# A change to a kernel

A Trainium2 kernel in raw Bass. Each change is traced through the code before it is run; then its result is given, and at the end why.

## The inputs

From the reference program:

~~~python
D_MODEL = 2048
BATCH = 1
SEQ = 128
DEPTH = 1
DEC_BATCH = 1
DEC_SEQ = 256
PAST_LEN = 128
GRID_W = 64
D_MIX = D_MODEL
D_A = D_MIX // 2
D_B = D_MIX - D_A
HEAD_A = 64
H_A = D_A // HEAD_A
CHUNK = 128
H_B = 8
HEAD_B = D_B // H_B
LORA_W = 64
LORA_A = 64
N_SHIFT = 4 * D_A + 2 * LORA_W + 2 * LORA_A
P_IN = N_SHIFT + 2 * D_B
PK_HEADS = 8
D_KEY = 256
HALF_KEY = D_KEY // 2
N_KEYS = 128
N_EXPERTS = N_KEYS * N_KEYS
TOPK = 16
TOKEN_BLOCK = 128
EPS = 1e-6
GN_EPS = 64e-5
kernel_name = "hybrid_rwkv7_chunkgmlp_peer_diffusion_step"
F32 = jnp.float32
_drawn_inputs = setup_inputs
def setup_inputs(seed: int = 0) -> dict:
    key = jax.random.key(seed)
    ks = jax.random.split(key, 40)
    nrm = lambda i, shape, s: jax.random.normal(ks[i], shape, F32) * s
    D = D_MODEL
    return {
        'x_prompt': nrm(0, (BATCH, SEQ, D), 1.0),
        'x_sample': nrm(1, (DEC_BATCH, DEC_SEQ, D), 1.0),
        'c': nrm(2, (DEC_BATCH, D), 1.0),
        'state_fwd': nrm(3, (DEC_BATCH, DEPTH, H_A, HEAD_A, HEAD_A), 0.5),
        'state_bwd': nrm(4, (DEC_BATCH, DEPTH, H_A, HEAD_A, HEAD_A), 0.5),
        'c_ctx': nrm(5, (D,), 1.0),
        'w_ada': nrm(6, (DEPTH, D, 6 * D), 0.5 * D ** -0.5),
        'b_ada': nrm(7, (DEPTH, 6 * D), 0.02),
        'g_pre1': 1.0 + nrm(8, (DEPTH, D), 0.02),
        'g_post1': 1.0 + nrm(9, (DEPTH, D), 0.02),
        'g_pre2': 1.0 + nrm(10, (DEPTH, D), 0.02),
        'g_post2': 1.0 + nrm(11, (DEPTH, D), 0.02),
        'w_in': nrm(12, (DEPTH, D, P_IN), D ** -0.5),
        'mu_shift': jax.random.uniform(ks[13], (DEPTH, N_SHIFT), F32),
        'w0': nrm(14, (DEPTH, 2, D_A), 0.5),
        'w2': nrm(15, (DEPTH, 2, LORA_W, D_A), 0.1),
        'a0': nrm(16, (DEPTH, 2, D_A), 0.3),
        'a2': nrm(17, (DEPTH, 2, LORA_A, D_A), 0.5 * LORA_A ** -0.5),
        'k_k': 0.85 + nrm(18, (DEPTH, D_A), 0.05),
        'k_a': 1.0 + nrm(19, (DEPTH, D_A), 0.05),
        'r_k': nrm(20, (DEPTH, H_A, HEAD_A), 0.1),
        'ln_x_w': 1.0 + nrm(21, (DEPTH, D_A), 0.02),
        'ln_x_b': nrm(22, (DEPTH, D_A), 0.02),
        'ln_v_w': 1.0 + nrm(23, (DEPTH, D_B), 0.02),
        'ln_v_b': nrm(24, (DEPTH, D_B), 0.02),
        'w_s': nrm(25, (DEPTH, H_B, CHUNK, CHUNK), CHUNK ** -0.5),
        'b_s': 1.0 + nrm(26, (DEPTH, H_B, CHUNK), 0.02),
        'w_out': nrm(27, (DEPTH, D_MIX, D), D_MIX ** -0.5),
        'w_query': nrm(28, (DEPTH, D, PK_HEADS * D_KEY), D ** -0.5),
        'sub_keys': nrm(29, (DEPTH, 2, PK_HEADS, N_KEYS, HALF_KEY), HALF_KEY ** -0.5),
        'expert_u': nrm(30, (DEPTH, N_EXPERTS, D), D ** -0.5),
        'expert_v': nrm(31, (DEPTH, N_EXPERTS, D), D ** -0.5),
    }
def setup_inputs(seed=0):
    import zlib
    import numpy as np
    out = dict(_drawn_inputs(seed))
    spreads = {}
    factors = {'state_fwd': 4.32,
     'state_bwd': 3.625,
     'g_post2': 8.0,
     'ln_x_w': 3.137,
     'ln_x_b': 3.403,
     'ln_v_w': 3.161,
     'ln_v_b': 3.412,
     'b_s': 3.206}
    for name, (base, spread) in spreads.items():
        noise = np.random.default_rng([zlib.crc32(name.encode()), seed]).standard_normal(out[name].shape)
        drawn = base * np.exp(spread * noise) if base else spread * noise
        out[name] = jnp.asarray(drawn.astype(out[name].dtype))
    for name, factor in factors.items():
        out[name] = (out[name] * factor).astype(out[name].dtype)
    return out
~~~

## The kernel

This version passes the check below. Parts that the changes do not touch are left out, as marked.

~~~python
from contextlib import ExitStack
import numpy as np
import concourse.bass as bass
from concourse import mybir
F32 = mybir.dt.float32
F32R = mybir.dt.float32r
U32 = mybir.dt.uint32
I32 = mybir.dt.int32
ALU = mybir.AluOpType
ACT = mybir.ActivationFunctionType
AX = mybir.AxisListType
P = 128
D = 2048
KD = D // P
CTX, LAT = 128, 256
T = CTX + LAT
# ... lines 17 to 22 left out
PAIRS = DA // P
# ... lines 24 to 27 left out
TOPK = 16
NK = 128
SLOTS = PKH * TOPK
# ... lines 31 to 72 left out
    def __init__(self, sem, start=0):
        self.sem, self.v = sem, start
class Chain:
    def __init__(self, eng, tally, it=None, per=0):
        self.eng, self.t, self.it, self.per, self.n = eng, tally, it, per, 0
    def at(self, n):
# ... lines 79 to 84 left out
    def wait(self, n=None):
        self.eng.wait_ge(self.t.sem, self.at(self.n if n is None else n))
# ... lines 87 to 100 left out
    def wait(self, eng, it, n):
        assert 1 <= n <= self.per, (n, self.per)
        eng.wait_ge(self.t.sem, it * self.per + self.t.v + n)
# ... lines 104 to 107 left out
def build_program(nc, x_t, c_t, cols_in, tables_in, spread_in, w_ada, w_in, w2a2, w_s, b_s, state_t, w_out, w_query,
                  keys_t, expert_u, expert_v, u_rows, y_out, state_out):
    ctx = ExitStack()
    def sem(name, start=0):
# ... lines 112 to 114 left out
    with ctx:
        ps = ctx.enter_context(nc.psum_tensor("ps", [P, 8, 512], F32))
# ... lines 117 to 119 left out
        mod = sb(ctx, "mod", [P, 96, 2])
# ... lines 121 to 123 left out
        def table(name):
            n = TABLE_NAMES.index(name)
            return tab[:, n, :] if n < NTAB else scan_tab[:, n - NTAB, :]
# ... lines 127 to 151 left out
        class Stream:
# ... lines 153 to 160 left out
            def first(self, sp, weights):
# ... lines 162 to 170 left out
            def high(self, act, it, n):
# ... lines 172 to 176 left out
                nc.scalar.activation(self.parts[n % len(self.parts)][0], self.raw[u], ACT.Copy).then_inc(hi_ready.sem, 1)
# ... lines 178 to 203 left out
            def two_drains(self, eng, parts, split, drains):
                first, both = parts[0] // RING, (parts[0] + parts[1]) // RING
                for start, end, drain in ((0, first, drains[0]), (first, both - 1, drains[1])):
# ... lines 207 to 228 left out
        ADA_FRONT = 32
        ada_used, ada_out, ada_turned = sem("ada_used"), sem("ada_out"), sem("ada_turned")
        ctx_modulated = sem("ctx_modulated")
        def ada_block(pe, c, w, bank, at, first=True, last=True):
            for k in range(KD):
                group = slice(32 * (k % 4), 32 * (k % 4) + 32)
                done = pe.matmul(ps[group, bank, at:at + P], c[:, k, :], w[:, k, :],
                                 start=(first and k < 4), stop=(last and k >= KD - 4))
            done.then_inc(ada_used.sem, 1)
# ... lines 238 to 250 left out
        class Modulate:
# ... lines 252 to 255 left out
            def vector(self, dve):
# ... lines 257 to 261 left out
                def context(k):
                    dve.wait_ge(dve_to_act.sem, dve_to_act.v + k + 1)
                    nc.vector.tensor_scalar(dst[:, k, 0:CTX], dst[:, k, 0:CTX], mod[:, self.scale_at + k, 0:1],
                                            mod[:, self.shift_at + k, 0:1], ALU.mult, ALU.add).then_inc(ctx_modulated.sem, 1)
# ... lines 266 to 274 left out
            def scalar(self, act):
                dst = self.dst
                ch = Chain(act, act_chain)
                for k in range(KD):
# ... lines 279 to 283 left out
                    nc.scalar.activation(hhi[:, k, :], dst[:, k, :], ACT.Copy).then_inc(act_to_dve.sem, 1)
# ... lines 285 to 289 left out
        with ExitStack() as s_scope, nc.Block() as block:
# ... lines 291 to 308 left out
            NADA = 6
# ... lines 310 to 312 left out
            at = NADA * KD * P
# ... lines 314 to 319 left out
            def _(sp):
# ... lines 321 to 323 left out
                for n in range(ADA_FRONT):
# ... lines 325 to 328 left out
                    if n >= NADA:
                        sp.wait_ge(ada_used.sem, n - NADA + 1)
# ... lines 331 to 338 left out
            def _(pe):
                pe.sem_inc(product_ready.sem, CREDIT)
                def turn(n):
                    block = FRONT_ORDER[n]
                    pe.wait_ge(ada_out.sem, n + 1)
                    pe.matmul(ps[:, SUM_BANK[part_of[n // 2]], 2 * block:2 * block + 2], ada_rows[:, n % 2, :],
                              table("pick")[:, 0:2], start=True, stop=True).then_inc(ada_turned.sem, 1)
# ... lines 346 to 358 left out
                for n in range(ADA_FRONT):
                    pe.wait_ge(ada_in[n % NADA].sem, 16 * (n // NADA + 1))
                    if n >= 2:
                        pe.wait_ge(ada_out.sem, n - 1)
# ... lines 363 to 384 left out
            def _(act):
# ... lines 386 to 394 left out
                def modulate(k):
# ... lines 396 to 401 left out
                    nc.scalar.activation(hhi[:, k, :], hf[:, k, :], ACT.Copy).then_inc(act_to_dve.sem, 1)
                for n in range(ADA_FRONT):
                    act.wait_ge(ada_used.sem, n + 1)
                    if n >= 2:
                        act.wait_ge(ada_turned.sem, n - 1)
                    nc.scalar.activation(ada_rows[:, n % 2, :], ps[:, 2 + n % 2, 0:P], ACT.Copy).then_inc(ada_out.sem, 1)
# ... lines 408 to 419 left out
                def drain_shift(it, u):
# ... lines 421 to 426 left out
                    nc.scalar.activation(grid[:, u, 1:GRID_H + 1, 1:GRID_W + 1],
                                         ps[:, u, CTX:T].rearrange("p (h w) -> p h w", w=GRID_W),
                                         ACT.Copy).then_inc(bank_free.sem, 1)
# ... lines 430 to 435 left out
            def _(dve):
# ... lines 437 to 455 left out
                def finish(part):
                    a, end = part_of.index(part), PART_ENDS[part]
                    size = end - a
                    dve.wait_ge(ada_turned.sem, 2 * end)
                    for first in (a, KD + a):
                        m = mod[:, first:first + size, :]
                        ch.done(nc.vector.tensor_tensor(
                            m, ps[:, SUM_BANK[part], 2 * first:2 * (first + size)].rearrange("p (j s) -> p j s", s=2),
                            col("b_ada", first, size).rearrange("p (j o) -> p j o", o=1).to_broadcast([P, size, 2]), ALU.add))
# ... lines 465 to 474 left out
                for k in range(KD):
                    first = part_of.index(part_of[k])
                    if k == first:
                        finish(part_of[k])
                    dve.wait_ge(dve_to_act.sem, dve_to_act.v + k + 1)
                    nc.vector.tensor_scalar(hf[:, k, 0:CTX], hf[:, k, 0:CTX], mod[:, KD + k, 0:1],
                                            mod[:, k, 0:1], ALU.mult, ALU.add).then_inc(ctx_modulated.sem, 1)
                    if k >= first + 2:
                        low(k - 2)
                    if k + 1 == PART_ENDS[part_of[k]]:
                        for i in range(max(first, k - 1), k + 1):
# ... lines 486 to 510 left out
            for r in range(NADA):
                ada_in[r].v = 16 * len(range(r, ADA_FRONT, NADA))
# ... lines 513 to 516 left out
        ada_buf = [x[:, :, :].rearrange("p k t -> p (k t)")[:, r * KD * P:(r + 1) * KD * P].rearrange("p (k c) -> p k c", k=KD)
                   for r in range(3)]
        mod_landed = raw_landed[RING:RING + 3]
        c32_ready, ada_kept = sem("c32_ready"), sem("ada_kept")
# ... lines 521 to 538 left out
        gates_in, gates = signal("gates_in", 4), signal("gates", 4)
# ... lines 540 to 543 left out
        def zb(first, it):
            return z[:, bass.ds(it + first, 1), :].rearrange("p o t -> p (o t)")
        def colr(name, it, more=0):
            return cols[:, bass.ds(it + (COLS[name][0] + more), 1)]
        def front_sums(pe, it, n, banks=(6, 7)):
            if n == 0:
                pe.wait_ge(lora_landed.sem, it * 16 + 16)
            if n >= 2:
                gates.wait(pe, it, n - 1)
            r = slice(64 * (n // 2), 64 * (n // 2) + 64)
            gates_in.inc(pe.matmul(ps[:, banks[n % 2], 0:T], lora[r, n % 2, :], z[r, (Z_LW, Z_LA)[n % 2], :], start=True, stop=True))
        def front_gates(act, it, d, banks=(6, 7)):
            gates_in.wait(act, it, 2 * d + 1)
            gates.inc(nc.scalar.activation(sg[d][:, :], ps[:, banks[0], 0:T], ACT.Sigmoid, bias=colr("w0", it, PAIRS * d)))
            gates_in.wait(act, it, 2 * d + 2)
            gates.inc(nc.scalar.activation(aa[d][:, :], ps[:, banks[1], 0:T], ACT.Sigmoid, bias=colr("a0", it, PAIRS * d)))
# ... lines 560 to 566 left out
        def front_step(dve, it, n):
            d = n // 4 if n < 8 else (n - 8) // 5
            fc = Chain(dve, front_chain, it, FRONT)
            if n < 8:
                k = n % 4
                fc.n = 7 * d + (0, 3, 4, 7)[k]
                if k == 0:
                    gates.wait(dve, it, 2 * d + 1)
                    if d:
                        fc.wait(7)
                    for i in range(TILES):
                        c = slice(i * P, (i + 1) * P)
                        fc.done(nc.vector.tensor_tensor_scan(cum[:, c], table("ones"), sg[d][:, c], 0.0, ALU.mult, ALU.add))
# ... lines 580 to 590 left out
            else:
                k = (n - 8) % 5
                fc.n = 14 + 3 * d + k
                if k == 0:
                    gates.wait(dve, it, 2 * d + 2)
# ... lines 596 to 609 left out
        with ExitStack() as c_scope, nc.Block() as block:
# ... lines 611 to 625 left out
            def _(sp):
# ... lines 627 to 630 left out
                for r in range(3):
                    sp.dma_start(ada_buf[r], w_ada[ADA_FRONT + r]).then_inc(mod_landed[r].sem, 16)
            @block.tensor
            def _(pe):
                for j in range(HB):
                    last = pe.matmul(ps[:, 0, 0:T], table("mean_db"), vz[:, j, :], start=(j == 0), stop=(j == HB - 1))
                last.then_inc(pe_to_dve.sem, 1)
                for j in range(PAIRS):
                    pe.wait_ge(squared.sem, j + 1)
                    last = pe.matmul(ps[0:16, 6, 0:T], table("heads16")[:, 16 * j:16 * j + 16], norm[:, j, :],
                                     start=(j == 0), stop=(j == PAIRS - 1))
                last.then_inc(squares_sum.sem, 1)
                for j in range(HB):
                    pe.wait_ge(act_to_pe.sem, act_to_pe.v + j // 2 + 1)
                    last = pe.matmul(ps[:, 1, 0:T], table("mean_db"), wide[:, j, :], start=(j == 0), stop=(j == HB - 1))
                last.then_inc(pe_to_act.sem, 1)
                pe.wait_ge(loads.sem, loads.v + 48)
                def turn(j):
# ... lines 649 to 652 left out
                    for c in range(TILES):
                        last = pe.transpose(ps[:, 2 + u, c * P:(c + 1) * P], vn[:, u, c * P:(c + 1) * P], table("ident"))
# ... lines 655 to 686 left out
            def _(act):
# ... lines 688 to 703 left out
                def copy(j):
# ... lines 705 to 707 left out
                    nc.scalar.activation(vt[:, j % RING, :], ps[:, 2 + j % RING, 0:T], ACT.Copy).then_inc(vt_ready.sem, 1)
# ... lines 709 to 773 left out
        with ExitStack() as d_scope, nc.Block() as block:
            def buf(name, shape):
                return sb(d_scope, name, shape)
            GR = 4
# ... lines 778 to 783 left out
            G = buf("G", [P, GR, TILES, 4, P])
            free = wide[:, :, :].rearrange("p b t -> p (b t)").rearrange("p (n g a t) -> p n g a t", n=2, g=GR, a=TILES)
            tn = free[:, 0]
            spare = wide[:, :, :].rearrange("p b t -> p (b t)")[:, GR * TILES * P:].rearrange("p (d a s t) -> p d a s t", d=2, a=TILES, s=2)
            kr_of = [[buf(f"kr{d}", [P, TILES, 2, P]) for d in range(2)], [spare[:, d] for d in range(2)]]
            xl = z[:, Z_VG:Z_VG + HB, :].rearrange("p b t -> p (b t)").rearrange("p (n g a t) -> p n g a t", n=2, g=GR, a=TILES)
            tt = buf("tt", [P, GR, TILES, P])
# ... lines 791 to 794 left out
            sa_ = [buf(f"sa{d}", [P, TILES, 2, HEAD]) for d in range(2)]
            s0 = [buf(f"s0_{d}", [P, 2, P]) for d in range(2)]
# ... lines 797 to 803 stand in the diff
            NL = len(LEVELS)
            y_copied, state_stored = sem("y_copied"), sem("state_stored")
# ... lines 806 to 811 left out
            xl_reset = sem("xl_reset")
            turned, tn_ready = signal("tn_turned", GR), signal("tn_ready", GR)
            xs_, xm = signal("x_products", NL * GR), signal("x_masked", NL * GR)
            tps, tadds = signal("t_products", (NL - 1) * GR), signal("t_added", (NL - 1) * GR)
            tt_products, tt_ready = signal("tt_products", NL * GR), signal("tt_ready", NL * GR)
# ... lines 817 to 823 left out
            every = [v_copied, gates_in, gates, centred, factors, multiplied, halves, operands, bonus_in,
                     bonus_sum, bonus_used, scores, scores_masked, init_ready, init_ready_dve, turned, tn_ready, xs_, xm, tps, tadds, tt_products,
                     tt_ready, toks, toks_ready, starts, rhs_in, rhs_ready, solved, solved_ready, state_sum,
# ... lines 827 to 833 stand in the diff
                return t.rearrange("p (a n s b) -> p a n s b", n=HEAD // b, s=2, b=b)[:, :, :, 1 - g // 2, :]
            def whole(t, g):
# ... lines 836 to 839 left out
            def _(sp):
# ... lines 841 to 843 left out
                def load_ada(j):
                    if j < PER_PAIR * PAIRS:
                        sp.wait_ge(ada_used.sem, ADA_FRONT + j - 2)
                        sp.dma_start(ada_buf[j % 3], w_ada[ADA_FRONT + j]).then_inc(mod_landed[j % 3].sem, 16)
                def one(it, front):
# ... lines 849 to 853 left out
                    for j in range(3, PER_PAIR + 2):
                        load_ada(PER_PAIR * it + j)
# ... lines 856 to 858 left out
                    load_ada(PER_PAIR * it + PER_PAIR + 2)
# ... lines 860 to 865 left out
            def _(pool):
                nc.gpsimd.memset(c48[:, :, :], 0.0).then_inc(c32_ready.sem, 1)
                pool.wait_ge(c32_ready.sem, 1)
                nc.gpsimd.tensor_copy(c48[:, :, 16:18], csil[:, :, :]).then_inc(c32_ready.sem, 1)
                eye = tab[:, TABLE_NAMES.index("ident"):TABLE_NAMES.index("ident") + 1, :].to_broadcast([P, GR * TILES, P])
                for n in range(2):
                    nc.gpsimd.tensor_copy(xl[:, n].rearrange("p g a t -> p (g a) t"), eye).then_inc(xl_reset.sem, GR)
                for it in range(PAIRS):
                    v_copied.inc(nc.gpsimd.tensor_copy(vs[:, :], zb(Z_V, it)))
                    ch = Chain(pool, pool_chain, it, 2)
                    for g in range(2):
# ... lines 877 to 879 left out
                        e = tab[:, TABLE_NAMES.index("ident"):TABLE_NAMES.index("ident") + 1, :].to_broadcast([P, TILES, P])
                        ch.link(nc.gpsimd.tensor_tensor(tt[:, g], G[:, g, :, 0, :], m, ALU.mult))
                        init_ready.inc(nc.gpsimd.tensor_tensor(tt[:, g], tt[:, g], e, ALU.add))
                    for lv, b in enumerate(LEVELS):
                        for g in range(GR):
                            tt_products.wait(pool, it, lv * GR + g + 1)
                            nc.gpsimd.tensor_copy(early(whole(xl[:, lv % 2], g), g, b),
                                                  early(table("ident"), g, b).to_broadcast([P, TILES, HEAD // b, b])
                                                  ).then_inc(xl_reset.sem, 1)
                    bonus_used.wait(pool, it, 1)
                    nc.gpsimd.tensor_scalar(zb(Z_K, it), zb(Z_K, it), colr("ln_x_b", it), None, ALU.add)
# ... lines 891 to 904 stand in the diff
                        toks.wait(act, it, 2 + d)
                        toks_ready.inc(nc.scalar.activation(btok[d][:, :, :, :].rearrange("p a b c -> p (a b c)"),
                                                            ps[:, 1 + d, :], ACT.Copy))
                def keep_values(it):
# ... lines 909 to 914 stand in the diff
                    if more:
                        operands.wait(act, it, 2)
                        halves.wait(act, it, 2)
# ... lines 918 to 925 stand in the diff
                            if n == 0:
                                front_gates(act, it + 1, 1)
# ... lines 928 to 930 left out
                    for turn, w in ((0, 2), (2, 1)):
                        n = 0 if turn == 0 else 1
                        for d in range(2):
                            rhs_in.wait(act, it, 2 * n + d + 1)
                            rhs_ready.inc(nc.scalar.activation(rs[d][:, 0:w], ps[:, 0 + d, 0:P * w].rearrange("p (a h v) -> p a h v", a=w, h=2), ACT.Copy))
                        if turn == 0:
                            ada_sums(it)
                        for d in range(2):
                            solved.wait(act, it, 2 * n + d + 1)
                            solved_ready.inc(nc.scalar.activation(sa_[d][:, turn:turn + w],
                                                                  ps[:, 2 + d, 0:P * w].rearrange("p (a h v) -> p a h v", a=w, h=2), ACT.Copy))
                    if not more:
# ... lines 943 to 946 left out
                    nc.scalar.activation(zb(Z_R, it), ps[:, 5, 0:T], ACT.Copy).then_inc(y_copied.sem, 1)
# ... lines 948 to 956 left out
            def _(dve):
# ... lines 958 to 975 left out
                def one(it, more, behind):
# ... lines 977 to 985 left out
                    for g in (2, 3):
                        scores_masked.wait(dve, it, 9 + g)
                        ch.link(nc.vector.tensor_tensor(tt[:, g], G[:, g, :, 0, :], scan_tables("two1").to_broadcast([P, TILES, P]), ALU.mult))
                        init_ready_dve.inc(nc.vector.tensor_tensor(
                            tt[:, g], tt[:, g], table("ident").rearrange("p (o t) -> p o t", o=1).to_broadcast([P, TILES, P]), ALU.add))
                    def state_starts():
                        dve.wait_ge(state_landed.sem, it * 16 + 16)
                        halves.wait(dve, it, 2)
                        for d in range(2):
                            f, l = TURN[d][1], TURN[d][2]
                            starts.inc(nc.vector.scalar_tensor_tensor(
                                out=s0[d][:, 0, :].rearrange("p (h v) -> p h v", h=2), in0=s_in[:, d:d + 1, :].to_broadcast([P, 2, HEAD]),
                                scalar=half[d][:, f:f + 1], in1=table("head_sum").rearrange("p (h v) -> p h v", h=2),
# ... lines 999 to 1003 left out
                    for lv, b in enumerate(LEVELS):
                        for g in range(GR):
                            xs_.wait(dve, it, lv * GR + g + 1)
                            dve.wait_ge(xl_reset.sem, it * (NL * GR) + lv * GR + g + 1)
                            mask = scan_tables(f"half{g // 2}_{b}")[:, 0, :]
                            xm.inc(nc.vector.tensor_tensor(
                                early(whole(xl[:, lv % 2], g), g, b), dense(ps[:, g % 2, 0:TILES * HEAD], b),
                                early(mask, g, b).to_broadcast([P, TILES, HEAD // b, b]), ALU.mult))
                        if lv == NL - 1:
                            break
                        for g in range(GR):
                            n = lv * GR + g
# ... lines 1016 to 1025 left out
                    for d in range(2):
# ... lines 1027 to 1033 left out
                        starts.inc(nc.vector.scalar_tensor_tensor(out=s0[d][:, 1, :], in0=stm[d][:, :], scalar=half2[d][:, 0:1],
                                                                  in1=table("head_sum"), op0=ALU.mult, op1=ALU.mult))
# ... lines 1036 to 1042 left out
                dve_chain.v += 9 * PAIRS
            @block.tensor
# ... lines 1045 to 1060 stand in the diff
                    for i in range(TILES):
                        last = pe.transpose(ps[:, 0, i * P:(i + 1) * P], vs[:, i * P:(i + 1) * P], table("ident"))
                    toks.inc(last)
                def turn_factors(it, d):
                    multiplied.wait(pe, it, 2 * d + 2)
                    for j in range(2):
                        c = slice(TURN[d][j] * P, (TURN[d][j] + 1) * P)
                        pe.transpose(ps[:, 1 + d, 2 * j * P:(2 * j + 1) * P], bq[d][:, c], table("ident"))
                        last = pe.transpose(ps[:, 1 + d, (2 * j + 1) * P:(2 * j + 2) * P], kq[d][:, c], table("ident"))
                    toks.inc(last)
                def one(it, more):
                    kr = kr_of[it % 2]
                    gates.wait(pe, it, 4)
                    for n in range(2 * TILES):
                        d, tile = n // TILES, n % TILES
                        c = slice(tile * P, (tile + 1) * P)
                        if tile == 0:
                            operands.wait(pe, it, d + 1)
# ... lines 1079 to 1084 stand in the diff
                                m = kr[d][heads[hh], tile, :, :].rearrange("p a t -> p (a t)")
                                last = pe.matmul(ps[:, 4 + 2 * ((n + 1) % 2) + hh, b * 2 * P:(b + 1) * 2 * P], src[d][heads[hh], c], m,
# ... lines 1087 to 1089 left out
                    def turn_first(g):
# ... lines 1091 to 1093 left out
                            init_ready_dve.wait(pe, it, g - 1)
                        for i in range(TILES):
# ... lines 1096 to 1101 stand in the diff
                    if more:
                        front_sums(pe, it + 1, 0)
                        front_sums(pe, it + 1, 1)
                    last_y = [None]
                    def y_of(tile):
                        if tile:
                            for d in range(2):
                                pe.matmul(ps[:, 5, tile * P:(tile + 1) * P], s0[d][:, TURN[d].index(tile) - 1, :], kr[d][:, tile, 1, :],
                                          start=(d == 0), stop=False)
                        out = [ps[heads[hh], 5, tile * P:(tile + 1) * P] for hh in range(2)]
                        for d in range(2):
                            turn = TURN[d].index(tile)
# ... lines 1114 to 1119 left out
                    def x_product(lv, g):
                        b = LEVELS[lv]
                        if lv * GR + g >= 2:
                            xm.wait(pe, it, lv * GR + g - 1)
                        if lv == 0:
# ... lines 1125 to 1127 left out
                                last = pe.matmul(ps[rows_, g % 2, i * HEAD:(i + 1) * HEAD].rearrange("p (n b) -> p n b", b=b),
                                                 G[:, g, i, 0, rows_], early(tn[:, g, i], g, b)[:, 0], start=True, stop=True)
# ... lines 1130 to 1135 stand in the diff
                    x_product(0, 2)
                    x_product(0, 3)
                    if more:
                        front_sums(pe, it + 1, 2)
                        front_sums(pe, it + 1, 3)
# ... lines 1141 to 1148 stand in the diff
                            if lv < NL - 1:
                                if m >= 2:
                                    tadds.wait(pe, it, m - 1)
                                for i in range(TILES):
                                    for rows_ in heads:
                                        last = pe.matmul(ps[rows_, 2 + g % 2, i * HEAD:(i + 1) * HEAD].rearrange("p (n b) -> p n b", b=b),
                                                         tt[:, g, i, rows_], early(xl[:, lv % 2, g, i], g, b)[:, 0], start=True, stop=True)
# ... lines 1156 to 1158 left out
                            for i in range(TILES):
                                for rows_ in heads:
                                    last = pe.matmul(ps[rows_, 4 + g % 2, i * HEAD:(i + 1) * HEAD].rearrange("p (n b) -> p n b", b=b),
                                                     xl[:, lv % 2, g, i, rows_], late(tt[:, g, i], g, b)[:, 0], start=True, stop=True)
                            tt_products.inc(last)
# ... lines 1164 to 1171 stand in the diff
                            if more:
# ... lines 1173 to 1179 stand in the diff
                        for d in range(2):
                            starts.wait(pe, it, 2 * n + d + 1)
# ... lines 1182 to 1193 left out
                        tt_ready.wait(pe, it, NL * GR)
                        for d in range(2):
                            rhs_ready.wait(pe, it, 2 * n + d + 1)
                            for j in range(w):
                                for hh in range(2):
                                    for rows_ in heads:
                                        last = pe.matmul(ps[rows_, 2 + d, (2 * j + hh) * HEAD:(2 * j + hh + 1) * HEAD],
                                                         tt[:, 2 * d + hh, TURN[d][turn + j], rows_], rs[d][:, j, hh, :],
# ... lines 1202 to 1208 stand in the diff
                                    tile = TURN[d][j]
                                    out = ps[:, 6 + d, j * P:(j + 1) * P]
# ... lines 1211 to 1236 left out
        def add_to_residual(branch, squares):
# ... lines 1238 to 1241 left out
            with nc.Block() as block:
# ... lines 1243 to 1268 left out
                def _(pe):
                    for k in range(KD):
                        pe.wait_ge(act_to_pe.sem, act_to_pe.v + 1 + k)
                        last = pe.matmul(ps[:, 7, 0:T], table("mean_d"), squares[:, k, :], start=(k == 0), stop=(k == KD - 1))
# ... lines 1273 to 1287 left out
        def query_high(act, n):
            act.wait_ge(w_landed[n].sem, 16)
            nc.scalar.activation(whi[:, n], raw[:, n], ACT.Copy).then_inc(w_high.sem, 1)
# ... lines 1291 to 1295 left out
        with ExitStack() as n_scope, nc.Block() as block:
# ... lines 1297 to 1306 left out
            def _(sp):
                sp.dma_start(spread[:, :], spread_in).then_inc(loads.sem, 16)
                st.first(sp, w_out)
# ... lines 1310 to 1317 left out
            def _(pe):
                for j in range(PAIRS):
                    pe.matmul(ps[:, j, 0:T], table("head_mean"), z[:, j, :], start=True, stop=True).then_inc(gn_mean.sem, 1)
                for j in range(PAIRS):
                    pe.wait_ge(squared.sem, squared.v + j + 1)
                    last = pe.matmul(ps[0:16, 0, 0:T], table("heads16")[:, 16 * j:16 * j + 16], z[:, Z_V + j, :],
# ... lines 1324 to 1347 left out
                pe.matmul(ps[:, 7, 0:T], table("mean_d"), square_sum, start=True, stop=False)
                pe.wait_ge(squared_out.sem, squared_out.v + KD)
                pe.matmul(ps[:, 7, 0:T], table("mean_d"), z[:, Z_U + KD - 1, :], start=False, stop=True).then_inc(pe_to_act.sem, 1)
# ... lines 1351 to 1356 left out
            def _(act):
# ... lines 1358 to 1363 left out
                nc.scalar.activation(hhi[:, PAIRS:KD, :], z[:, Z_U:Z_U + HB, :], ACT.Copy).then_inc(y_high.sem, 1)
                for n in range(RING):
                    st.high(act, 0, n)
                for j in range(PAIRS):
                    act.wait_ge(y_ready.sem, j + 1)
                    nc.scalar.activation(hhi[:, j, :], z[:, j, :], ACT.Copy).then_inc(y_high.sem, 1)
# ... lines 1370 to 1374 left out
                def gated_out(it, u):
                    o = flat(z[:, bass.ds(it * RING + u + OUT_AT, 1), :])
                    nc.scalar.activation(o[:, 0:CTX], ps[:, u, 0:CTX], ACT.Copy,
                                         scale=mod[:, bass.ds(it * RING + u + 32, 1), 0:1].rearrange("p o s -> p (o s)"))
                    nc.scalar.activation(o[:, CTX:T], ps[:, u, CTX:T], ACT.Copy,
                                         scale=mod[:, bass.ds(it * RING + u + 32, 1), 1:2].rearrange("p o s -> p (o s)")
# ... lines 1381 to 1395 left out
            def _(dve):
# ... lines 1397 to 1423 left out
                for j in range(PAIRS - 3, PAIRS):
                    low(j)
                dve.wait_ge(y_split.sem, PAIRS + 1)
                nc.vector.memset(square_sum, 0.0).then_inc(sq_added.sem, 1)
                ch = Chain(dve, dve_chain)
                dve.wait_ge(ada_kept.sem, PAIRS)
                finish_modulation(ch, ADA_FRONT, 96, mod[:, ADA_FRONT:96, :])
                dve.sem_inc(out_gates.sem, 1)
                ch.close()
                def add_square(it, u):
                    dve.wait_ge(squared_out.sem, it * RING + squared_out.v + u + 1)
# ... lines 1435 to 1470 left out
        assert EARLY_DOTS + sum(SCAT_DOTS) + REST == SLOTS and EARLY_DOTS <= TOPK
        TURN_OF = 12
        TURNS = (REST - 4) // TURN_OF
        assert REST == TURNS * TURN_OF + 4 and M_SCAT % 2 == 0 and M_REST % 2 == 0
# ... lines 1475 to 1479 left out
        gates = sb(ctx, "gates", [P, TILES, SLOTS])
        halves_at = sb(ctx, "halves_at", [P, 2 * TILES * SLOTS])
        first, second = [halves_at[:, n * TILES * SLOTS:(n + 1) * TILES * SLOTS].rearrange("p (t s) -> p t s", t=TILES) for n in range(2)]
        slot = halves_at[:, 0:3 * LAT].rearrange("p (a t) -> p a t", a=3)
# ... lines 1484 to 1490 left out
        def carve(frees, *shape):
# ... lines 1492 to 1494 left out
            assert frees[0] <= 16384
# ... lines 1496 to 1568 left out
        def high_of(act, m):
            act.wait_ge(w_landed[raw_at(m)].sem, landings(m))
            act.wait_ge(prod.sem, m - 1)
            nc.scalar.activation(whi[:, m % 2], u_raw[raw_at(m)], ACT.Copy).then_inc(w_high.sem, 1)
        def up_product(pe, r, bank):
            for k in range(KD):
                moving_hi, moving_lo = hhi[:, k, CTX:T], hlo[:, k, CTX:T]
                pe.matmul(bank, whi[:, r, k, :], moving_hi, start=(k == 0), stop=False)
                pe.matmul(bank, whi[:, r, k, :], moving_lo, start=False, stop=False)
                last = pe.matmul(bank, wlo[:, r, k, :], moving_hi, start=False, stop=(k == KD - 1))
# ... lines 1579 to 1582 left out
        with nc.Block() as block:
            @block.sync
            def _(sp):
# ... lines 1586 to 1636 left out
                def groups(r, at):
                    sp.dma_start(gate_in[:, r].rearrange("p e t -> p (e t)"),
                                 gate_table[:, bass.ds(at, 2), :].rearrange("p e t -> p (e t)")).then_inc(gate_landed[r].sem, 16)
                    sp.dma_start(act_in[:, r].rearrange("p e t -> p (e t)"),
                                 act_table[:, bass.ds(at, 2), :].rearrange("p e t -> p (e t)")).then_inc(gate_landed[r].sem, 16)
# ... lines 1642 to 1661 left out
            def _(act):
# ... lines 1663 to 1668 left out
                for h in range(PKH):
                    m = h * PER_HEAD
                    for n in range(2):
                        act.wait_ge(prod.sem, m + n + 1)
                        nc.scalar.activation(qs[:, n, :], ps[:, n, 0:T], ACT.Copy).then_inc(q_out.sem, 1)
                        high_of(act, m + n + 2)
                    if h == 0:
                        for j in range(4):
                            act.wait_ge(ht_turned.sem, j + 1)
                            nc.scalar.activation(htok[:, j * 512:(j + 1) * 512], ps[:, (6, 3)[j % 2], :], ACT.Copy
# ... lines 1679 to 1681 left out
                    for n in range(2):
# ... lines 1683 to 1685 left out
                        nc.scalar.activation(score[:, n, :, :].rearrange("p t k -> p (t k)"), ps[:, 4 + n, 0:T], ACT.Copy
# ... lines 1687 to 1689 left out
                def gate_quad(q):
                    act.wait_ge(fa_mask.sem, q + 1)
                    for t in range(4):
                        f = fa[:, (4 * q) % 8 + t, :]
                        nc.scalar.activation(f, f, ACT.Copy, scale=slot[:, 0, 4 * q + t:4 * q + t + 1]).then_inc(fa_act.sem, 1)
                def copies(q):
# ... lines 1696 to 1699 left out
                    nc.scalar.activation(stage[:, s % 2, :, t0:t0 + 4],
                                         ps[:, (0, 1, 4, 5)[q % 4], :].rearrange("p (t i) -> p i t", t=4),
                                         ACT.Copy).then_inc(staged.sem, 1)
# ... lines 1703 to 1705 left out
                for n in range(UPRE):
                    gelu(M_PRE + n, U_PRE + n)
                    high_of(act, M_PRE + n + 2)
                    if n == UPRE - 4:
                        act.wait_ge(chosen.sem, 1)
                        nc.scalar.activation(gates[:, :, :], gates[:, :, :], ACT.Exp).then_inc(gates_exp.sem, 1)
                    if n == UPRE - 2:
                        act.wait_ge(slots_turned.sem, 1)
                        nc.scalar.activation(slot[:, :, :], ps[:, 4:7, 0:LAT], ACT.Copy).then_inc(slots_here.sem, 1)
# ... lines 1715 to 1730 left out
                def rest(it, n):
# ... lines 1732 to 1741 left out
                    nc.scalar.activation(whi[:, r], source, ACT.Copy).then_inc(w_high.sem, 1)
# ... lines 1743 to 1749 left out
                nc.scalar.activation(act_hi[:, 0], act_in[:, 0], ACT.Copy).then_inc(act_high.sem, 1)
                act.wait_ge(ug_used.sem, SLOTS)
                nc.scalar.activation(dots[:, :], dots[:, :], ACT.Gelu_apprx_tanh).then_inc(weights_in.sem, 1)
                def period(it, j, more=True):
                    if more:
# ... lines 1755 to 1757 left out
                        nc.scalar.activation(act_hi[:, (j + 1) % 2], act_in[:, (j + 1) % 2], ACT.Copy).then_inc(act_high.sem, 1)
                        for e in range(2):
# ... lines 1760 to 1762 left out
                            nc.scalar.activation(whi[:, e], v_raw[r], ACT.Copy).then_inc(w_high.sem, 1)
# ... lines 1764 to 1784 left out
                nc.scalar.activation(accs[:, :], accs[:, :], ACT.Copy, scale=tok_sum[:, 0:1]).then_inc(evicted.sem, 1)
            @block.tensor
            def _(pe):
                def first_queries():
                    for k in range(KD):
                        pe.wait_ge(dve_to_pe.sem, dve_to_pe.v + k + 1)
                        for r in range(2):
                            if k == 0:
                                pe.wait_ge(w_low[r].sem, 1)
                            bank = ps[:, r, 0:T]
# ... lines 1795 to 1799 left out
                def query(m, i):
# ... lines 1801 to 1803 left out
                    bank = ps[:, u, 0:T]
# ... lines 1805 to 1855 left out
                def table_quad(q):
                    bank = (0, 1, 4, 5)[q % 4]
# ... lines 1858 to 1880 left out
                def down(it, b, first=False, last=False):
# ... lines 1882 to 1886 left out
                    for tile in range(2):
                        ah, al = [t[:, b // 2, r, tile * P:(tile + 1) * P] for t in (act_hi, act_lo)]
                        for c in range(4):
                            bank, part = ps[:, 4 * tile + c, :], slice(c * 512, (c + 1) * 512)
# ... lines 1891 to 1948 left out
            def _(dve):
# ... lines 1950 to 1969 left out
                def choose(h, ch):
# ... lines 1971 to 1982 left out
                    at = slice(h * TOPK, (h + 1) * TOPK)
# ... lines 1984 to 2098 left out
                nc.vector.tensor_tensor(dots[:, :], dots[:, :], gates[:, 0, :], ALU.mult).then_inc(weights_ready.sem, 1)
# ... lines 2100 to 2206 left out
~~~

## The check

Each version is built for the chip and then run in the instruction-level simulator with its race detector on. The run must end, and the outputs must be finite and agree with the reference within bounds. A version can fail by a data race, a semaphore race, a deadlock, NaN or inf, wrong values, a read of memory that it has not written, or a refusal by the build. The simulator fills memory that was never written with NaN and refuses most reads of bytes that still belong to an earlier tile.

## Change 1, to the kernel above

~~~diff
--- before.py
+++ after.py
@@ -797,7 +797,9 @@
             c48 = buf("c48", [P, KD, 48])
             ada_row = buf("ada_row", [P, P])
             PER_PAIR = (3 * KD * 2 - ADA_FRONT) // PAIRS
-            ADA_SLOTS = [(1, 0), (1, 2), (2, 0), (2, 2), (3, 0), (3, 2), (4, 0), (5, 0)]
+            ADA_EARLY, ADA_LEVELS = 5, (1, 2, 3)
+            ADA_LATE = len(ADA_LEVELS)
+            assert ADA_EARLY + ADA_LATE == PER_PAIR
             TURN = [(0, 1, 2), (0, 2, 1)]
             heads = [slice(0, HEAD), slice(HEAD, P)]
             LEVELS = (2, 4, 8, 16, 32, 64)
@@ -827,7 +829,7 @@
                      state_out_ready, y_sum]
             def tiled(t):
                 return t.rearrange("p (a t) -> p a t", a=TILES)
-            INIT_BANK = (3, 0, 2, 3)
+            INIT_BANK = (2, 0, 3, 2)
             def early(t, g, b):
                 return t.rearrange("p (a n s b) -> p a n s b", n=HEAD // b, s=2, b=b)[:, :, :, g // 2, :]
             def late(t, g, b):
@@ -891,14 +893,14 @@
                 ch.close(PAIRS)
             @block.scalar
             def _(act):
-                def ada_copy(it):
-                    act.wait_ge(ada_used.sem, ADA_FRONT + PER_PAIR * (it + 1))
-                    act.wait_ge(ada_turned.sem, ADA_FRONT + it)
-                    nc.scalar.activation(ada_row[:, :], ps[:, 7, 0:P], ACT.Copy).then_inc(ada_out.sem, 1)
+                def ada_copy(it, late):
+                    act.wait_ge(ada_used.sem, ADA_FRONT + PER_PAIR * it + (PER_PAIR if late else ADA_EARLY))
+                    act.wait_ge(ada_turned.sem, ADA_FRONT + 2 * it + late)
+                    nc.scalar.activation(ada_row[:, :], ps[:, 7 if late else 3, 0:P], ACT.Copy).then_inc(ada_out.sem, 1)
                 def ada_sums(it):
-                    act.wait_ge(ada_turned.sem, ADA_FRONT + it + 1)
+                    act.wait_ge(ada_turned.sem, ADA_FRONT + 2 * (it + 1))
                     a = ADA_FRONT + PER_PAIR * it
-                    nc.scalar.activation(mod[:, a:a + PER_PAIR, :], ps[:, 7, P:P + 2 * PER_PAIR].rearrange("p (j s) -> p j s", s=2),
+                    nc.scalar.activation(mod[:, a:a + PER_PAIR, :], ps[:, 0, T:T + 2 * PER_PAIR].rearrange("p (j s) -> p j s", s=2),
                                          ACT.Copy).then_inc(ada_kept.sem, 1)
                 def keep_factors(it):
                     for d in range(2):
@@ -909,6 +911,7 @@
                     toks.wait(act, it, 1)
                     toks_ready.inc(nc.scalar.activation(vtok[:, :], ps[:, 0, 0:T], ACT.Copy))
                 def one(it, more):
+                    ada_copy(it, 0)
                     for g in range(GR):
                         turned.wait(act, it, g + 1)
                         tn_ready.inc(nc.scalar.activation(tn[:, g], tiled(ps[:, INIT_BANK[g], 0:T]), ACT.Copy))
@@ -918,8 +921,8 @@
                         front_gates(act, it + 1, 0)
                     for n in range(NL * GR):
                         g, b = n % GR, LEVELS[n // GR]
-                        if (n // GR, g) == ADA_SLOTS[-1]:
-                            ada_copy(it)
+                        if (n // GR, g) == (ADA_LEVELS[-1] + 1, 0):
+                            ada_copy(it, 1)
                         tt_products.wait(act, it, n + 1)
                         tt_ready.inc(nc.scalar.activation(late(whole(tt, g), g, b), dense(ps[:, 4 + g % 2, 0:TILES * HEAD], b), ACT.Copy))
                         if more:
@@ -1045,16 +1048,22 @@
             def _(pe):
                 def ada(it, slot):
                     j = PER_PAIR * it + slot
-                    if slot == 0:
+                    if j == 0:
                         pe.wait_ge(c32_ready.sem, 2)
-                        if it < PAIRS - 1:
-                            gates.wait(pe, it + 1, 4)
+                    late = slot >= ADA_EARLY
+                    n = slot - ADA_EARLY if late else slot
+                    if slot == ADA_EARLY and it < PAIRS - 1:
+                        gates.wait(pe, it + 1, 4)
                     pe.wait_ge(mod_landed[j % 3].sem, mod_landed[j % 3].v + 16 * (j // 3 + 1))
-                    at = 16 - 2 * slot
-                    ada_block(pe, c48[:, :, at:at + 32], ada_buf[j % 3], 7, 0, first=(slot == 0), last=(slot == PER_PAIR - 1))
-                def ada_turn(it):
-                    pe.wait_ge(ada_out.sem, ADA_FRONT + it + 1)
-                    pe.matmul(ps[:, 7, P:P + 2 * PER_PAIR], ada_row[:, :], table("pick")[:, 0:2 * PER_PAIR], start=True, stop=True
+                    at = 16 - 2 * n
+                    ada_block(pe, c48[:, :, at:at + 32], ada_buf[j % 3], 7 if late else 3, 0,
+                              first=(n == 0), last=(slot in (ADA_EARLY - 1, PER_PAIR - 1)))
+                def ada_turn(it, late):
+                    pe.wait_ge(ada_out.sem, ADA_FRONT + 2 * it + late + 1)
+                    if it:
+                        pe.wait_ge(ada_kept.sem, it)
+                    at, n = (T + 2 * ADA_EARLY, 2 * ADA_LATE) if late else (T, 2 * ADA_EARLY)
+                    pe.matmul(ps[:, 0, at:at + n], ada_row[:, :], table("pick")[:, 0:n], start=True, stop=True
                               ).then_inc(ada_turned.sem, 1)
                 def turn_values(it):
                     v_copied.wait(pe, it, 1)
@@ -1079,6 +1088,7 @@
                         if n == 1:
                             pe.wait_ge(y_copied.sem, it + 1)
                         if n >= 2:
+                            ada(it, n - 2)
                             scores_masked.wait(pe, it, 2 * n - 2)
                         for b, src in enumerate((bq, kq)):
                             for hh in range(2):
@@ -1096,6 +1106,7 @@
                             last = pe.transpose(ps[:, INIT_BANK[g], i * P:(i + 1) * P], tt[:, g, i], table("ident"))
                         turned.inc(last)
                     toks_ready.wait(pe, it, 3)
+                    ada(it, 4)
                     turn_first(0)
                     turn_first(1)
                     scores_masked.wait(pe, it, 12)
@@ -1130,6 +1141,7 @@
                         xs_.inc(last)
                     x_product(0, 0)
                     x_product(0, 1)
+                    ada_turn(it, 0)
                     turn_first(2)
                     tn_ready.wait(pe, it, 1)
                     turn_first(3)
@@ -1141,8 +1153,6 @@
                     for lv, b in enumerate(LEVELS):
                         for g in range(GR):
                             m = lv * GR + g
-                            if g == 2 and (lv, g) in ADA_SLOTS:
-                                ada(it, ADA_SLOTS.index((lv, g)))
                             xm.wait(pe, it, m + 1)
                             if lv > 0:
                                 tt_ready.wait(pe, it, m - GR + 1)
@@ -1164,8 +1174,8 @@
                         if lv == NL - 1:
                             break
                         for g in range(GR):
-                            if g == 2:
-                                ada(it, ADA_SLOTS.index((lv + 1, 0)))
+                            if g == 2 and lv + 1 in ADA_LEVELS:
+                                ada(it, ADA_EARLY + ADA_LEVELS.index(lv + 1))
                             tadds.wait(pe, it, lv * GR + g + 1)
                             x_product(lv + 1, g)
                         if lv == 0:
@@ -1173,7 +1183,7 @@
                                 gates.wait(pe, it + 1, 4)
                             bonus_in.wait(pe, it, 1)
                             bonus_sum.inc(pe.matmul(ps[:, 6, 0:T], table("head_sum"), bon[:, :], start=True, stop=True))
-                    ada_turn(it)
+                    ada_turn(it, 1)
                     bonus_used.wait(pe, it, 1)
                     for turn, w in ((0, 2), (2, 1)):
                         n = 0 if turn == 0 else 1
@@ -1202,7 +1212,6 @@
                                                          start=True, stop=True)
                             solved.inc(last)
                         if turn == 0:
-                            pe.wait_ge(ada_kept.sem, it + 1)
                             for d in range(2):
                                 solved_ready.wait(pe, it, d + 1)
                                 for j in range(2):
~~~

### Trace

1. Diff, in order.
- Constants: `ADA_SLOTS` becomes `ADA_EARLY = 5` and `ADA_LEVELS = (1, 2, 3)`.
- `INIT_BANK` changes from (3,0,2,3) to (2,0,3,2).
- ACT: `ada_copy(it, late)` reads bank 3 or bank 7 into `ada_row`; `ada_sums` reads bank 0, columns T:T+16.
- ACT `one`: the early copy comes first, and the late copy comes before (level 4, g 0).
- PE `ada`: slots 0-4 go to bank 3 and slots 5-7 to bank 7. The `c32_ready` wait runs only at j = 0, and the `gates` wait moves to slot 5.
- PE `ada_turn(it, late)`: writes bank 0 at columns 384:394 or 394:400, with a new wait on `ada_kept >= it`.
- PE score loop: `ada(it, n - 2)` for n = 2..5, then `ada(it, 4)` before `turn_first(0)`.
- PE: `ada_turn(it, 0)` after `x_product(0, 1)`; late slots in the x_product loop; `ada_turn(it, 1)` after the levels. The `ada_kept` wait in turn 0 is removed.

2. Counts. PAIRS = 1024/128 = 8 and PER_PAIR = (96-32)/8 = 8 = 5+3, so the assert holds. Score trips n = 2,3,4,5 give slots 0..3, then slot 4. Late slots 5,6,7 come at lv+1 = 1,2,3 with g == 2. Each slot is issued once and in order, as the `j % 3` ring needs.

3. Operands. `at = 16 - 2*n` is 16..8 for the early slots and 16..12 for the late ones. The window `at:at+32` puts the two `csil` columns (16:18) at 2n, with zeros elsewhere. `first=(n == 0)` starts slots 0 and 5; `last` names slots 4 and 7. `table("pick")[:, 0:10]` and `[:, 0:6]` match the row counts. The sums land at T+0..9 and T+10..15, and `mod[:, a:a+8]` reads 16 columns in slot order. The values are right.

4. Semaphores. For it = 0, early: ACT waits `ada_used >= 37` and `ada_turned >= 32`, then raises `ada_out` to 33, which PE awaits. Late: used 40, turned 33, out 34. `ada_sums` waits turned 34. For it = 3, early: used 61, turned 38, out 39, kept 3. For it = 7, late: used 96, turned 47, out 48. All are consistent, and `ada_row` is rewritten only after the previous turn read it.

5. Can the early copy deadlock ACT? It waits on `ada(it, 4)`, which PE issues after `toks_ready.wait(pe, it, 3)`. The calls of `keep_values` and `keep_factors` are left out, but `one` previously opened with `turned` waits that sit behind the same `toks_ready` wait on PE. The new wait therefore adds no dependency of that kind.

6. Weight loads. `load_ada` for j waits `ada_used >= 32 + j - 2`, that is, block j-3 consumed. PE now needs j = 8it+3 during the scores. SP lines 849-853, ahead of those loads, are left out, so a cycle there cannot be shown.

7. Bank 3 for the early sums. Its previous use is `solved` (2+d, d=1), which ACT reads in `solved_ready`. Slot 0 comes at n = 2, after `pe.wait_ge(y_copied.sem, it + 1)` at n = 1. The `one` body on ACT issues `y_copied` behind the solved copies, and ScalarE is strict FIFO. Does `turn_first(2)`, now in bank 3, overwrite uncopied sums? No: `ada_turn(it, 0)` ahead of it waits for `ada_out`.

8. Bank 2 for `turn_first(0)`. The second factor's transposes used bank 1+1 = 2, and `toks_ready.wait(pe, it, 3)` covers their copy. `turn_first(3)` reuses bank 2 behind `tn_ready.wait(pe, it, 1)`, which is precisely g = 0's copy.

9. Bank 7 for the late sums. Slot 5 waits `gates(it+1, 4)` when a next pair exists, so the front sums have been read, and the scores were drained by `scores_masked.wait(pe, it, 12)`. Nothing open there.

10. Bank 0, early turn. PE order is `x_product(0, 0)` into `ps[rows_, 0, ...]` with `xs_` = 1, `x_product(0, 1)` into bank 1, then `ada_turn(it, 0)` writing `ps[:, 0, 384:394]`. What does DVE do with bank 0 meanwhile? At lv = 0, g = 0 it runs `xs_.wait(dve, it, 1)` and reads `dense(ps[:, g % 2, 0:TILES * HEAD], b)`, which is bank 0, columns up to 192, on all partitions. Its other wait is `xl_reset`, raised by Pool.

11. Does any PE wait before the turn cover that read? `ada_turn` waits `ada_out` (raised by ACT's copy of bank 3) and `ada_kept >= it` (previous pair). The first xm wait inside `x_product` needs `lv * GR + g >= 2`, so products 0 and 1 carry none. `xm.wait(pe, it, 1)` comes only with `x_product(0, 2)`, after the turn. DVE's `xm` waits on nothing that the turn raises. Neither direction is ordered, for any of the eight pairs.

12. Do disjoint columns rescue it? The Trainium skill's PSUM page says that a TensorE write and a VectorE read in the same bank and quadrant collide even at disjoint columns; protection must be by bank, not by address. The turn writes all four quadrants, and so does the DVE read. Cross-engine order needs a semaphore, and none exists.

13. Late turn, same question. It follows the last level, where `xm.wait(pe, it, m + 1)` reached m = 23, so DVE has finished with bank 0. ACT's `ada_sums` comes after its turn-0 `rhs_ready` copies; PE then writes banks 2 and 3 and waits for `solved_ready`, issued behind `ada_sums` on ACT. The removed `ada_kept` wait protected bank 7, which `ada_sums` no longer reads.

14. Does the early data survive? Later bank 0 writes span at most 0:384, apart from the late turn's 394:400, and a starting matmul clears bits, not bytes. The values would hold if timing were kind.

15. Weighing. Values and counts close; the unseen SP lines leave a small doubt about a hang. The definite fault is the unordered pair in bank 0: the early `ada_turn` write against DVE's first `xm` read, present from it = 0. The forecast is a race report on a PSUM bank conflict.

Verdict before the run: it fails with a data race (chance of passing: 14 in 100).

### Result

The version failed with a data race.

~~~text
PsumBankConflict: PSUM bank conflict (core 0): DVE READ(ps) and the earlier PE WRITE(ps) both use PSUM bank 0, partitions 0-31, and nothing orders them: the earlier instruction is PE instruction #3180 and engine DVE is only synchronized with PE instructions through #3173.
Prior Instruction I-5476 :  PE Matmult wait:S[ada_out]>=33 out=[dt.float32@ps_set+384:[[4096, 128], [1, 10]]] in=[dt.float32@tab_set+384:[[512, 128], [1, 10]], dt.float32@ada_row_set:[[128, 128], [1, 128]]] start_tensor_calc=True stop_tensor_calc=True tile_size=(128, 128) tile_position=(0, 0)  update:S[ada_turned]++1
Current Instruction I-3586 : DVE TensorTensor wait:S[xl_reset]>=1 out=[dt.float32@z_set+16128:[[19200, 128], [4, 96], [1, 2]]] in=[dt.float32@ps_set:[[4096, 128], [1, 192]], dt.float32@scan_tab_set+1792:[[3456, 128], [0, 3], [4, 32], [1, 2]]] op=AluOpType.mult  update:S[x_masked]++1
~~~

## Trying a fix

Steps 10 and 11 found this fault. The PE Matmult at `ps_set+384` (#3180) is `ada_turn(it, 0)`; DVE's `TensorTensor`, synchronized with PE only through #3173, is the first `xm` read. A repair can give the turn bank 0 alone: before `x_product(0, 0)`, once `tn_ready` reaches 2.

~~~diff
--- before.py
+++ after.py
@@ -1140,7 +1140,8 @@
                                                  G[:, g, i, 0, rows_], early(tn[:, g, i], g, b)[:, 0], start=True, stop=True)
                         xs_.inc(last)
+                    tn_ready.wait(pe, it, 2)
+                    ada_turn(it, 0)
                     x_product(0, 0)
                     x_product(0, 1)
-                    ada_turn(it, 0)
                     turn_first(2)
                     tn_ready.wait(pe, it, 1)
~~~

ACT's copy of `turn_first(1)` out of bank 0 now precedes the turn, and `xs_` from the later `x_product(0, 0)` orders DVE's read after it. Both transposes behind `tn_ready` 2 are already issued, so the wait adds no cycle. The late turn follows `xm` 24, and `turn_first(2)` still follows the copy of bank 3. The remaining risk is a fault in later pairs, such as the left-out SP waits ahead of `load_ada`. Chance of passing: 82 in 100.

The patched version passed the check.

The check ends without a conflict, so the patched version orders the early turn against DVE's read in every pair; it was not run on a chip. The patch cures the fault. It gives up issuing `x_product(0, 0)` and `x_product(0, 1)` ahead of the turn and its `ada_out` wait. The turn need not stand before `x_product(0, 0)`: another place, not run here, is after `turn_first(3)`, behind `xm.wait(pe, it, 1)`, with the `ada_out` wait kept ahead of `turn_first(2)`.

## Why change 1 failed

Before the change the pair's only `ada_turn` wrote bank 7, after the last `xm` waits, so no turn stood in bank 0 beside DVE's read.

The rule comes from the message and the PSUM page: a TensorE write and a VectorE read of one bank and quadrant must be ordered. That page measured `PSUM_COLLISION` and mostly wrong read data, so a chip run whose timing overlaps the two would be harmed (not run).

The trace in hindsight. Steps 10 to 12 decided it and hold. Recounted: 61, 38, 39 for pair 3 and 96, 47, 48 for pair 7 hold, as do the column ranges. Step 6 stopped at left-out SP lines; the failing run got as far as the first pair's turn, and the patched version, with the same ada slots on PE, ran to the end, so their placement does not hang. Step 5 rested partly on unprinted calls, and step 7 took the starting credit of `y_copied` unseen. The patched version also keeps the sums in bank 0 and passes, which bears out steps 13 and 14. No second fault showed.

To carry over. When a matmul is moved or retargeted to unused columns of a PSUM bank, list every other engine's access to that bank, in the quadrants that the matmul writes, near the new issue point, and find the wait or chain of waits that orders each with it; disjoint columns do not help.
